# A change to a kernel

A Trainium2 kernel in raw Bass. Each change is traced through the code before it is run; then its result is given, and at the end why.

## The inputs

From the reference program:

~~~python
D_MODEL = 1024
BATCH = 1
SEQ = 512
DEPTH = 1
CONV_DIM = D_MODEL
CONV_KERNEL = 31
SSM_EXPAND = 2
SSM_DIM = SSM_EXPAND * D_MODEL
SSM_HEAD_DIM = 64
SSM_HEADS = SSM_DIM // SSM_HEAD_DIM
SSM_GROUPS = 4
SSM_STATE = 128
SSM_CONV = 4
SSM_CHUNK = 128
SSM_BC = 2 * SSM_GROUPS * SSM_STATE
FFN_DIM = 2816
FFN_CONV = 3
DN_ALPHA = (2 * DEPTH) ** 0.25
DN_BETA = (8 * DEPTH) ** -0.25
LN_EPS = 1e-5
RMS_EPS = 1e-5
IN_SIZES = (2 * CONV_DIM, SSM_DIM, SSM_DIM + SSM_BC, SSM_HEADS, D_MODEL, D_MODEL)
IN_DIM = sum(IN_SIZES)
DEPTH_2 = 2
N_META = 16
MIX_WIDTH = D_MODEL
ATTN_WIDTH = MIX_WIDTH // 2
CONV_WIDTH = MIX_WIDTH - ATTN_WIDTH
HEAD_DIM = 64
N_Q_HEADS = ATTN_WIDTH // HEAD_DIM
N_KV_HEADS = 2
GROUP = N_Q_HEADS // N_KV_HEADS
KV_WIDTH = N_KV_HEADS * HEAD_DIM
CONV_GROUPS = 8
CONV_K = 3
WINDOW = 128
BLOCK = 128
LEAD_PAD = BLOCK - N_META
ROPE_THETA = 500000.0
ROT_DIM = HEAD_DIM // 4
D_FF = 4 * D_MODEL
IN_WIDTH = ATTN_WIDTH + 2 * KV_WIDTH + 3 * CONV_WIDTH
def setup_inputs(seed=0):
    out = dict(first_inputs(seed))
    for name, value in second_inputs(seed + 1).items():
        if name != "x":
            out[name + "_2"] = value
    return out
def setup_inputs(seed=0):
    import zlib
    import numpy as np
    out = dict(_drawn_inputs(seed))
    spreads = {}
    factors = {'conv_dw_b': 4.177,
     'conv_ln_g': 3.74,
     'conv_ln_b': 7.72,
     'ssm_conv_b': 6.191,
     'ssm_d': 6.994,
     'ssm_norm_w': 3.715,
     'ffn_dw_b': 6.411,
     'sinks_2': 8.0}
    for name, (base, spread) in spreads.items():
        noise = np.random.default_rng([zlib.crc32(name.encode()), seed]).standard_normal(out[name].shape)
        drawn = base * np.exp(spread * noise) if base else spread * noise
        out[name] = __import__('jax').numpy.asarray(drawn.astype(out[name].dtype))
    for name, factor in factors.items():
        out[name] = (out[name] * factor).astype(out[name].dtype)
    return out
~~~

## The kernel

This version passes the check below. Parts that the changes do not touch are left out, as marked.

~~~python
import math
from contextlib import ExitStack
import numpy as np
import concourse.bass as bass
from concourse import mybir
F32 = mybir.dt.float32
F32R = mybir.dt.float32r
ALU = mybir.AluOpType
ACT = mybir.ActivationFunctionType
AX_X = mybir.AxisListType.X
P = 128
D = 1024
# ... lines 13 to 32 left out
LAYERS = 2
# ... lines 34 to 56 left out
def make_plan():
# ... lines 58 to 64 left out
    for name, n, nm, nk in first + [(f"{a}_{l}", n, nm, nk) for l in range(LAYERS) for a, n, nm, nk in layer]:
# ... lines 66 to 71 left out
def _place_cols():
    at = 0
    for name, n in [("ln_in_g", KD), ("ln_in_b", KD), ("conv_w", KD * TAPS), ("conv_b", KD), ("conv_ln_g", KD),
                    ("conv_ln_b", KD), ("ssm_w", XBCT * 4), ("ssm_b", XBCT), ("ssm_d", XT), ("ssm_norm", XT),
                    ("ln1_g", KD), ("ln1_b", KD), ("ffn_w", 2 * FT * 3), ("ffn_b", 2 * FT), ("ln2_g", KD),
                    ("ln2_b", KD)] + [(f"{a}_{l}", n) for l in range(LAYERS) for a, n in
# ... lines 78 to 84 left out
CONST1 = {"ident": 0, "ones": 128, "causal": 256, "last": 384}
# ... lines 86 to 88 left out
def build(nc, xT, metaT, wstream, cols_d, heads_d, const1_d, const2_d, acs_d, outT):
    ctx = ExitStack()
    with ctx:
# ... lines 92 to 192 left out
        PS = ctx.enter_context(nc.psum_tensor("PS", [P, 8 * 512], F32))
        def bank(b, n=512, off=0, parts=P):
            return PS[0:parts, b * 512 + off:b * 512 + off + n]
# ... lines 196 to 210 left out
        def span_of(l):
            return Span(l + 1 < LAYERS)
        def first_step(l):
            return 0 if l + 1 < LAYERS else 2
# ... lines 215 to 225 left out
        ident, ones = const1[:, 0:128], const1[:, 128:256]
# ... lines 227 to 238 left out
        def norm_sems(name, what="pe act dve hi lo"):
            return {a: sem(f"{name}_{a}") for a in what.split()}
# ... lines 241 to 272 left out
        norm_sem = {a: norm_sems(a, what) for a, (_, what) in norms.items()}
        def layer_counters(l):
# ... lines 275 to 278 left out
            for a, (nk, _) in norms.items():
                y["n_" + a] = {e: Counter(s, l * (1 if e in ("pe", "std") else nk)) for e, s in norm_sem[a].items()}
            return y
        layers = [layer_counters(l) for l in range(LAYERS)]
# ... lines 283 to 307 left out
        def _(sp):
# ... lines 309 to 329 left out
        def _(pool):
# ... lines 331 to 350 left out
                        nc.gpsimd.tensor_tensor(acc, acc, prod[w][:, :], ALU.add).then_inc(prod_used, 1)
            def add_squares(n, span):
                a = acc2[:, 0:span.n]
                for k in range(1, KD):
                    after(pool, n["sq"], k + 1)
                    nc.gpsimd.drain()
                    nc.gpsimd.tensor_tensor(a, sq3[0][:, 0:span.n] if k == 1 else a, sq3[k % 2][:, 0:span.n], ALU.add
                                            ).then_inc(n["acc"].sem, 2 if k == 1 else 1)
            low(PLAN["ffn_up"].u0 + 1)
            for l, y in enumerate(layers):
                for stage, n, span in ((f"in_{l}", y["n_pre"], every), (f"up0_{l}", y["n_mpre"], span_of(l))):
                    low(PLAN[stage].u0 + 1)
                    add_squares(n, span)
        @block.tensor
        def _(pe):
            def passes(out, wslot, blk, hi, lo, first, last):
                wh, wl = whi[wslot][:, blk * P:(blk + 1) * P], wlo[wslot][:, blk * P:(blk + 1) * P]
                n = len(out)
                for o, h in zip(out, hi):
                    nc.tensor.matmul(o, wh, h, start=first, stop=False)
                for o, h in zip(out, lo):
                    nc.tensor.matmul(o, wh, h, start=False, stop=False)
                for j in range(n):
                    mm = nc.tensor.matmul(out[j], wl, hi[j], start=False, stop=last)
                return mm
            def claim(stage, i, s):
                hold(pe, lo_ready, stage.u0 + s + 1 + 2 * i, "pe")
                hold(pe, psum_free[stage.slot(s)], stage.used(i, s), "pe")
            def tile(stage, hi, lo, width, parts, s, m, ks, base=None, stride=None, first=0):
                slot = stage.slot(s)
                base = slot * 2 * parts if base is None else base
                out = [bank(base + m * parts + h, width) for h in range(parts)]
                for k in ks:
                    cs = [k * (stride or width * parts) + first + h * width for h in range(parts)]
                    mm = passes(out, slot, m * stage.nk + k, [hi[:, c:c + width] for c in cs],
                                [lo[:, c:c + width] for c in cs], k == 0, k == stage.nk - 1)
                if ks[-1] == stage.nk - 1:
                    mm.then_inc(tile0_done if m < stage.nm - 1 else unit_done, 1)
            def linear(stage, hi, lo, width, parts=1, ready=None, together=0, hooks=None, amid=None,
                       end=None, stride=None, first=0, begun=0, behind=0):
                hooks, amid, end = hooks or {}, amid or {}, end or stage.n
                all_k = range(stage.nk)
                def unit(i, s):
                    claim(stage, i, s)
                    for m in range(stage.nm):
                        if m and isinstance(i, int) and 2 * i + s in amid:
                            amid[2 * i + s]()
                        tile(stage, hi, lo, width, parts, s, m, all_k, None, stride, first)
                def early(units, ks):
                    for k in ks:
                        ready(k)
                        for s in units:
                            for m in range(stage.nm):
                                tile(stage, hi, lo, width, parts, s, m, [k], None, stride, first)
                straight = max([2 if ready else 0] + [u + 1 for u in (*hooks, *amid)])
                straight = min(straight + straight % 2, end)
                for u in range(begun, straight):
                    i, s = u // 2, u % 2
                    if ready and u == 0:
                        claim(stage, 0, 0)
                        if together:
                            claim(stage, 0, 1)
                            early((0, 1), range(together))
                        early((0,), range(together, behind or stage.nk))
                        if behind:
                            claim(stage, 0, 1)
                        for k in range(behind, stage.nk if behind else 0):
                            early((0,), [k])
                            early((1,), [k - behind])
                    elif (together or behind) and u == 1:
                        for m in range(stage.nm):
                            tile(stage, hi, lo, width, parts, 1, m, range(together or stage.nk - behind, stage.nk), None,
                                 stride, first)
                    else:
                        unit(i, s)
                    if u in hooks:
                        hooks[u]()
                if straight // 2 < end // 2:
                    with pe.Fori(straight // 2, end // 2) as i:
                        for s in range(2):
# ... lines 431 to 441 stand in the diff
                nc.tensor.matmul(bank(6), ones, acc1[:, :], start=not pe_odd, stop=True).then_inc(n["pe"].sem, 1)
            def normed(n):
                return lambda k: after(pe, n["lo"], k + 1)
            def sum_squares(n, nk, b, span=every):
                after(pe, n["acc"], nk)
                w = span.width
                for h in range(span.parts):
                    mm = nc.tensor.matmul(bank(b + h, w), ones, acc2[:, h * w:(h + 1) * w], start=True, stop=True)
                mm.then_inc(n["pe"].sem, 1)
            def linear2(stage, hi, lo, span, *args, **more):
                linear(stage, hi, lo, span.width, span.parts, *args, **more)
            def unscaled(n, stage, span=every, end=None):
                slot = stage.slot(0)
                def sums():
                    pe.wait_ge(psum_free[slot], stage.used(0, 0) + 1)
                    sum_squares(n, KD, (slot * 2 + 1) * span.parts, span)
                linear2(stage, ahi, alo, span, normed(n), 4, {1: sums}, {2: lambda: after(pe, n["std"], 1)}, end,
                        stride=L, first=span.first)
            def free_banks(stage):
                for k in range(2):
                    pe.wait_ge(psum_free[stage.slot(k)], stage.used(0, k))
# ... lines 463 to 468 stand in the diff
            for k in range(KD):
                after(pe, n_in["lo"], k + 1)
                for stage in pair:
                    tile(stage, ahi, alo, T, 1, 0, 0, [k])
            tile(PLAN["xbc"], ahi, alo, T, 1, 0, 1, range(KD))
            def dt_tokens():
                pe.wait_ge(dt_ready, 2)
                for j, t in enumerate((dtt[6], dtt[5])):
                    for c in range(CHUNKS):
                        mm = nc.tensor.transpose(bank(4, 32, j * 128 + c * 32), t[0:32, c * P:(c + 1) * P],
                                                 const1[0:32, 0:32])
                mm.then_inc(dt_ps, 1)
            def chunk_ends():
                pe.wait_ge(dt_tok, 1)
                nc.tensor.matmul(bank(5, 128), last_row, tok[:, 0:128], start=True, stop=True).then_inc(end_ps, 1)
            linear(PLAN["xbc"], ahi, alo, T, begun=1, hooks={DT_AT - 1: dt_tokens, DT_AT + 1: chunk_ends})
            pe.wait_ge(ends_ok, 1)
            stage = PLAN["z_glu"]
            with pe.Fori(0, GROUPS) as g:
                def z_glu(u, m):
                    if m == 0:
                        claim(stage, 2 * g + u // 2, u % 2)
                    tile(stage, ahi, alo, T, 1, u % 2, m, range(KD), 4 + 2 * stage.slot(u % 2))
                def x_transposes(j):
                    hold(pe, x_ok, g * GP + (j + 1), "pe")
                    hold(pe, xdt_ok, g * GP + max(j - 1, 0), "pe")
                    for c in range(CHUNKS):
                        mm = nc.tensor.transpose(bank(j % 2, P, c * P), x_slot[j % 2][:, c * P:(c + 1) * P], ident)
                    mm.then_inc(xt_ps, 1)
                def head(q):
                    j, hh = q // 2, q % 2
                    if hh == 0:
                        hold(pe, y_ok, g * GP + max(j - 1, 0), "pe")
                    hold(pe, mc_ok, g * GH + (q + 1), "pe")
                    for c in range(CHUNKS):
                        o = PS[64 * hh:64 * hh + 64, (j % 2) * 512 + c * P:(j % 2) * 512 + (c + 1) * P]
                        mm = nc.tensor.matmul(o, xdt[:, c * T + q * 64:c * T + q * 64 + 64],
                                              m_slot[hh][:, c * P:(c + 1) * P], start=True, stop=(c == 0))
                        if c:
                            mm = nc.tensor.matmul(o, st[:, (c - 1) * T + q * 64:(c - 1) * T + q * 64 + 64],
                                                  c_slot[hh][:, c * P:(c + 1) * P], start=False, stop=True)
                    mm.then_inc(y_mm, 1)
                z_glu(0, 0)
                pe.wait_ge(conv4_out, XBCT)
                hold(pe, b_ok, g + 1, "pe")
                hold(pe, st_ok, g, "pe")
                for c in range(CHUNKS - 1):
                    mm = nc.tensor.transpose(bank(2, P, c * P), b_slot[:, c * P:(c + 1) * P], ident)
                mm.then_inc(bt_ps, 1)
                hold(pe, y_ok, g * GP, "pe")
                x_transposes(0)
                x_transposes(1)
                z_glu(0, 1)
                x_transposes(2)
                x_transposes(3)
                hold(pe, cbm_ok, g, "pe")
                for c in range(CHUNKS):
                    mm = nc.tensor.matmul(bank(3, P, c * P), b_slot[:, c * P:(c + 1) * P],
                                          cut(xbc, g * T + (CT0 * T + c * P), P), start=True, stop=True)
                mm.then_inc(cb_ps, 1)
                z_glu(1, 0)
                hold(pe, xds_ok, g + 1, "pe")
                hold(pe, bt_ok, g + 1, "pe")
                for c in range(CHUNKS - 1):
                    mm = nc.tensor.matmul(bank(c), bt_sb[:, c * P:(c + 1) * P], xds[:, c * T:(c + 1) * T],
                                          start=True, stop=True)
                mm.then_inc(st_ps, 1)
                z_glu(1, 1)
                hold(pe, st_ok, g + 1, "pe")
                head(0)
                head(1)
                z_glu(2, 0)
                head(2)
                head(3)
                z_glu(2, 1)
                head(4)
                head(5)
                z_glu(3, 0)
                head(6)
                head(7)
                z_glu(3, 1)
            pe.wait_ge(y_ok, XT)
            def group_sums():
                pe.wait_ge(ysq_sum, XT)
                pe.wait_ge(v_ok, KD)
                for g in range(GROUPS):
# ... lines 555 to 560 stand in the diff
                mean(n_conv, vout_ok)
# ... lines 562 to 571 stand in the diff
                for t in range(2):
                    hold(pe, psum_free[0], (stage.u0 + 1) // 2 + 2 * i + (t - 1), "pe")
                    for s in range(2):
                        slot = stage.slot(s)
                        hold(pe, lo_ready, stage.u0 + 4 * i + (2 * t + s + 1), "pe")
                        for k in range(FT // 2):
                            kk = s * (FT // 2) + k
                            if k in (0, FT // 2 - 2):
                                pe.wait_ge(flo_ok, kk + (FT // 2 - 2 if k == 0 else 2))
# ... lines 581 to 588 stand in the diff
                span, n0 = span_of(l), first_step(l)
                near, far = stage.slot(1) * 4, stage.slot(0) * 4
                def part(u, m, ks=range(KD)):
                    if m == 0 and ks[0] == 0:
                        i, s = (u - 1) // 2, (u - 1) % 2
                        pe.wait_ge(lo_ready, stage.u0 + u + 1)
                        if u == 3:
                            pe.wait_ge(psum_free[stage.slot(1)], stage.used(0, 1) + 1)
                        else:
                            pe.wait_ge(psum_free[stage.slot(s)], stage.used(i, s) + 1)
                    tile(stage, ahi, alo, HALF, 2, u % 2, m, ks, near)
                def swap(j):
                    if j >= 2:
                        after(pe, y["rope_ok"], j - 1)
                    for h in range(2):
                        mm = nc.tensor.matmul(bank(far + 2 * (j % 2) + h, HALF), const2[:, 0:128],
                                              qraw[:, j * L + h * HALF:j * L + (h + 1) * HALF], start=True, stop=True)
                    mm.then_inc(y["swap_ps"].sem, 1)
                pe.wait_ge(psum_free[stage.slot(0)], stage.used(1, 0) + 1)
                pe.wait_ge(const2_in, 16 * (l + 1))
                swap(0)
                swap(1)
                part(3, 0)
                swap(2)
                swap(3)
                part(3, 1)
                swap(4)
                after(pe, y["rope_ok"], 4)
                after(pe, y["vch_ok"], 1)
# ... lines 618 to 623 stand in the diff
                    if n > n0:
                        after(pe, y["sc_ok"], n - n0)
                    k0 = WIN * keys(b)[0]
                    for j in range(4):
                        mm = nc.tensor.matmul(bank(far + j // 2, 256 - k0, (j % 2) * 256 + k0),
                                              qpad[64 * z:64 * z + 64, j * QPAD + b * WIN:j * QPAD + (b + 1) * WIN],
                                              kpad[64 * z:64 * z + 64, b * WIN + k0:(b + 2) * WIN], start=True, stop=True)
                    mm.then_inc(y["sc_ps"].sem, 1)
                def turn_p(n):
                    after(pe, y["p_ok"], n - n0 + 1)
                    if n > n0:
                        after(pe, y["o_ok"], n - n0)
                    else:
                        after(pe, y["v_ok"], 1)
                    if n >= n0 + 3 and n % 2:
                        after(pe, y["ya_ok"], (n - n0) // 2)
                    for kb in keys(n // 2):
                        for j in range(4):
                            mm = nc.tensor.transpose(bank(far + 2 + kb, P, j * P),
                                                     sc[n % 2][:, j * 256 + kb * P:j * 256 + (kb + 1) * P], ident)
                    mm.then_inc(y["pt_ps"].sem, 1)
                def outputs(n):
                    b, z = n // 2, n % 2
                    after(pe, y["pt_ok"], n - n0 + 1)
                    for j in range(4):
                        for kb in keys(b):
                            v0_ = (b + kb) * WIN + 64 * z
                            mm = nc.tensor.matmul(bank(far + 2, 64, j * 64),
                                                  pT[z][:, kb * 512 + j * P:kb * 512 + (j + 1) * P],
                                                  vtok[:, v0_:v0_ + 64], start=(kb == keys(b)[0]), stop=(kb == 1))
                    mm.then_inc(y["o_ps"].sem, 1)
                def turn_y(b):
                    after(pe, y["dg_ok"], b - n0 // 2 + 1)
                    for j in range(4):
                        mm = nc.tensor.matmul(bank(far + 3, P, j * P), y_tok[:, b * 512 + j * P:b * 512 + (j + 1) * P],
                                              diag[b % 2][:, :], start=True, stop=True)
                    mm.then_inc(y["yt_ps"].sem, 1)
                for n in range(STEPS):
                    u, m = 4 + n // 2, n % 2
                    if n > n0:
                        turn_p(n - 1)
                    if n >= n0:
                        scores(n)
                    part(u, m, range(KD // 2))
                    if n > n0:
                        outputs(n - 1)
                    part(u, m, range(KD // 2, 3 * KD // 4))
                    if n >= n0 + 3 and n % 2:
# ... lines 672 to 681 stand in the diff
                    after(pe, y["n_attn" if k < 4 else "n_conv"]["lo"], k % 4 + 1)
# ... lines 683 to 697 stand in the diff
            def split_first(u):
                act.wait_ge(raw_in[u % 2], 16 * (u // 2 + 1))
                nc.scalar.activation(whi[u % 2][:, :], raw[u % 2][:, :], ACT.Copy).then_inc(hi_ready, 1)
            def split_next(stage, i, s):
                if isinstance(i, int) and stage.u0 + 2 * i + s + 2 >= UNITS:
                    hold(act, unit_done, stage.u0 + s + 2 * i + 1, "act")
                    return
                slot = stage.slot(s)
                hold(act, unit_done, stage.u0 + s + 1 + 2 * i, "act")
                hold(act, raw_in[slot], 16 * i + 16 * ((stage.u0 + s) // 2 + 2), "act")
                nc.scalar.activation(whi[slot][:, :], raw[slot][:, :], ACT.Copy).then_inc(hi_ready, 1)
            def evacuate(stage, body, first=0, end=None):
                def unit(i, s):
                    split_next(stage, i, s)
                    body(i, s, stage.slot(s))
                unit_loop(act, stage, unit, first, end)
            def ln_squares(n, src, beside=None, pe_odd=True):
                for k in range(KD):
                    if beside and k in beside:
                        beside[k]()
                    after(act, n["dve"], centred(k, pe_odd))
                    if pe_odd and k % 2 and k > 1:
                        after(act, n["pe"], 1 + k // 2)
                    nc.scalar.activation(sq1[k % 2][:, :], src[:, k * T:(k + 1) * T], ACT.Square).then_inc(n["act"].sem, 1)
            def ln_std(n, pe_odd=True):
                after(act, n["pe"], 2 + (KD // 2 if pe_odd else 0))
                nc.scalar.activation(std[:, 0:T], bank(6), ACT.Sqrt, bias=col("eps5", 0), scale=1.0 / D
                                     ).then_inc(n["act"].sem, 1)
            def ln_out(n, src, g, b, func, dst, hi, tiles=range(KD), pe_odd=True):
                for k in tiles:
                    after(act, n["dve"], summed(pe_odd) + k + 1)
                    nc.scalar.activation(dst(k), src[:, k * T:(k + 1) * T], func, bias=col(b, k), scale=col(g, k))
                    if hi is not None:
                        drain()
                        nc.scalar.activation(hi[:, k * T:(k + 1) * T], dst(k), ACT.Copy).then_inc(n["hi"].sem, 1)
                    else:
                        drain()
                        fold(layers[0]["n_pre"], "mix_pre_0", k)
            def square(n, k, src, span=every):
                if k >= 2:
                    after(act, n["acc"], k - 1)
                dst = sq3[k % 2][:, 0:span.n]
                nc.scalar.activation(dst if src.shape == dst.shape else split2(dst), src, ACT.Square).then_inc(n["sq"].sem, 1)
            def root(n, nk, b, span=every):
                after(act, n["pe"], 1)
                nc.scalar.activation(span.fit(std[:, 0:span.n]), span.psum(b), ACT.Sqrt, bias=col("eps6", 0),
                                     scale=1.0 / (nk * P)).then_inc(n["std"].sem, 1)
            def fold(n, g, k, span=every):
                t = span.of(hres, k)
                nc.scalar.activation(span.of(ahi, k), t, ACT.Copy, scale=col(g, k)).then_inc(n["hi"].sem, 1)
                square(n, k, t, span)
            act.wait_ge(params_in, 48)
            ln_squares(n_in, x_in, {2: lambda: split_first(0), 4: lambda: split_first(1)})
            ln_std(n_in)
            ln_out(n_in, x_in, "ln_in_g", "ln_in_b", ACT.Identity, lambda k: x_in[:, k * T:(k + 1) * T], ahi)
            stage = PLAN["dt"]
            split_next(stage, 0, 0)
            nc.scalar.activation(dtt[0][:, :], bank(0, parts=32), ACT.Identity, bias=heads[:, 0:1]
                                 ).then_inc(psum_free[0], 1)
            def dt_exponential():
                drain()
                nc.scalar.activation(dtt[1][:, :], dtt[0][:, :], ACT.Abs)
                nc.scalar.activation(heads[:, 2:3], heads[:, 1:2], ACT.Exp)
                drain()
                nc.scalar.activation(dtt[2][:, :], dtt[1][:, :], ACT.Exp, scale=-1.0).then_inc(dt_exp, 1)
            stage = PLAN["xbc"]
            def xbc_unit(i, s, slot):
                for m in range(2):
                    k = 4 * i + (2 * s + m)
                    nc.scalar.activation(cut(xbc, 2048 * i + (2 * s + m) * T, T), bank(2 * slot + m), ACT.Identity,
                                         bias=col("ssm_b", k), scale=col("ssm_w", 4 * k + 3)).then_inc(conv4_acc, 1)
                for m in range(2):
                    if m == 0:
                        hold(act, conv4_tap, 2 * i + (s + 1), "act")
                    else:
                        hold(act, psum_free[slot], stage.used(i, s) + 1, "act")
                    tile = cut(xbc, 2048 * i + (2 * s + m) * T, T)
                    nc.scalar.activation(tile, tile, ACT.Silu).then_inc(conv4_out, 1)
            evacuate(stage, xbc_unit, 0, 2)
            dt_exponential()
# ... lines 778 to 802 left out
            with act.Fori(0, GROUPS) as g:
# ... lines 804 to 846 left out
                nc.scalar.activation(rstd[:, 0:1], ident[:, 0:1], ACT.Exp, scale=0.0)
# ... lines 848 to 960 left out
            for l, y in enumerate(layers):
# ... lines 962 to 968 left out
                near, far = stage.slot(1) * 4, stage.slot(0) * 4
                span, n0 = span_of(l), first_step(l)
                for u in range(3):
# ... lines 972 to 979 left out
                    if u == 1:
                        root(y["n_pre"], KD, far + 2)
                split_next(stage, 1, 1)
                after(act, y["v_ps"], 1)
                nc.scalar.activation(vtok[:, P:KPAD], PS[:, (far + 2) * 512:(far + 2) * 512 + NB * P], ACT.Copy
# ... lines 985 to 994 left out
                def turned_p(n):
# ... lines 996 to 999 left out
                    nc.scalar.activation(pT[n % 2][:, k0:1024], PS[:, (far + 2) * 512 + k0:(far + 4) * 512], ACT.Copy
# ... lines 1001 to 1008 left out
                def turned_y(b):
                    after(act, y["yt_ps"], b - n0 // 2 + 1)
                    t0_, skip = max(b * WIN - LEAD, 0), LEAD if b == 0 else 0
                    for j in range(4):
                        o = nc.scalar.activation(ya[:, j * L + t0_:j * L + t0_ + WIN - skip],
                                                 bank(far + 3, WIN - skip, j * P + skip), ACT.Copy,
# ... lines 1015 to 1037 left out
                root(y["n_conv"], 4, near)
# ... lines 1039 to 1066 left out
                for h in range(2):
                    stage = PLAN[f"up{h}_{l}"]
# ... lines 1069 to 1092 left out
                    stage = PLAN[f"down{h}_{l}"]
# ... lines 1094 to 1109 left out
        def _(dve):
# ... lines 1111 to 1484 left out
            for l, y in enumerate(layers):
# ... lines 1486 to 1493 left out
                near, far = stage.slot(1) * 4, stage.slot(0) * 4
# ... lines 1495 to 1504 left out
                def rope(j):
# ... lines 1506 to 1509 left out
                    v.tensor_tensor(split2(rot[:, 0:L]), split2(sin), wide(far + 2 * (j % 2)), ALU.mult)
# ... lines 1511 to 1513 left out
                def c_gate(j):
                    dve.wait_ge(tile0_done, stage.z0 + 4 + j)
                    drain()
                    v.tensor_tensor(split2(cgate[j % 2][:, :]), wide(near), split2(rstd_sq[:, :]), ALU.mult)
                def gated(j):
                    dve.wait_ge(unit_done, stage.u0 + 4 + j)
                    drain()
                    v.tensor_tensor(split2(upad[j % 2][:, 2:2 + L]), wide(near + 2), split2(cgate[j % 2][:, :]), ALU.mult
# ... lines 1522 to 1531 left out
                def b_gate(j):
# ... lines 1533 to 1539 left out
                    v.tensor_tensor(acc, acc, wide(near + 2 * m), ALU.mult).then_inc(y["yc_ok"].sem, 1)
# ... lines 1541 to 1556 left out
                def softmax(n):
# ... lines 1558 to 1565 left out
                    v.scalar_tensor_tensor(s3, PS[:, far * 512:(far + 2) * 512].rearrange("p (j k) -> p j k", j=4)[:, :, k0:256],
# ... lines 1567 to 1578 left out
                def output(n):
# ... lines 1580 to 1588 left out
                    v.tensor_tensor(o3, bank(far + 2, 256).rearrange("p (j n) -> p j n", j=4),
                                    den.unsqueeze(2).to_broadcast([P, 4, 64]), ALU.mult).then_inc(y["o_ok"].sem, 1)
                def token_scale(b):
# ... lines 1592 to 1596 left out
                    v.tensor_scalar(diag[b % 2][:, :], ident, small[:, 56 + b:57 + b], None, ALU.mult
# ... lines 1598 to 1647 left out
                for h in range(2):
                    stage = PLAN[f"up{h}_{l}"]
# ... lines 1650 to 1682 left out
                if l + 1 < LAYERS:
# ... lines 1684 to 1691 left out
def _stream(i):
# ... lines 1693 to 1728 left out
    for l in range(LAYERS):
# ... lines 1730 to 1737 left out
        for h in range(2):
            pairs(f"up{h}_{l}", up[:, h * FFH:(h + 1) * FFH])
            singles(f"down{h}_{l}", down[h * FFH:(h + 1) * FFH])
    return s.reshape(UNITS, P, UNIT)
def _columns(i):
# ... lines 1743 to 1754 left out
    for l in range(LAYERS):
# ... lines 1756 to 1764 left out
def _constants():
# ... lines 1766 to 1772 left out
    cos, sin = np.ones((P, L), np.float32), np.zeros((P, L), np.float32)
# ... lines 1774 to 1814 left out
~~~

## The check

Each version is built for the chip and then run in the instruction-level simulator with its race detector on. The run must end, and the outputs must be finite and agree with the reference within bounds. A version can fail by a data race, a semaphore race, a deadlock, NaN or inf, wrong values, a read of memory that it has not written, or a refusal by the build. The simulator fills memory that was never written with NaN and refuses most reads of bytes that still belong to an earlier tile.

## Change 1, to the kernel above

~~~diff
--- before.py
+++ after.py
@@ -431,11 +431,15 @@
                             unit(i, s)
                 if straight < end and end % 2:
                     unit(end // 2, 0)
+            def spin(turns, b=7):
+                for _ in range(turns):
+                    nc.tensor.matmul(bank(b, 128, 384), ident, ones, start=True, stop=True)
             def mean(n, ready):
                 pe.wait_ge(ready, KD)
                 nc.tensor.matmul(bank(4), ones, acc1[:, :], start=True, stop=True).then_inc(n["pe"].sem, 1)
             def variance(n, pe_odd=True):
                 for k in range(1, KD, 2) if pe_odd else ():
+                    spin(9 if k == 1 else 5)
                     after(pe, n["act"], k + 1)
                     nc.tensor.matmul(bank(6), ones, sq1[1][:, :], start=(k == 1), stop=False).then_inc(n["pe"].sem, 1)
                 after(pe, n["dve"], summed(pe_odd))
@@ -463,6 +467,7 @@
             pe.wait_ge(params_in, 48)
             mean(n_in, xin_ok)
             variance(n_in)
+            spin(30)
             pair = PLAN["dt"], PLAN["xbc"]
             for stage in pair:
                 claim(stage, 0, 0)
@@ -555,6 +560,7 @@
                     mm = nc.tensor.matmul(bank(4 + g), ones, sumsq[:, g * T:(g + 1) * T], start=True, stop=True)
                 mm.then_inc(ss_ps, 1)
             def conv_variance():
+                spin(11)
                 variance(n_conv, False)
             def conv_mean():
                 pe.wait_ge(ss_std, GROUPS)
@@ -562,10 +568,13 @@
             linear(PLAN["gate_b"], ahi, alo, T, amid={2: group_sums})
             linear(PLAN["ssm_out"], yn_hi, yn_lo, T, ready=lambda k: pe.wait_ge(ylo_ok, k + 1), behind=XT // 2)
             linear(PLAN["gate_a"], ahi, alo, T, hooks={1: conv_mean, 2: conv_variance})
+            spin(14)
             linear(PLAN["conv_out"], chi, clo, T, ready=normed(n_conv))
             linear(PLAN["w_o"], mixhi, mixlo, T, ready=lambda k: pe.wait_ge(mixlo_ok, k + 1))
+            spin(7)
             mean(n_1, r1_ok)
             variance(n_1)
+            spin(30)
             linear(PLAN["ffn_up"], ahi, alo, T, ready=normed(n_1), together=4)
             stage = PLAN["ffn_down"]
             with pe.Fori(0, KD // 2) as i:
@@ -581,8 +590,10 @@
                             mm = passes([bank(4 + 2 * t)], slot, k, [fhi[:, kk * T:(kk + 1) * T]],
                                         [flo[:, kk * T:(kk + 1) * T]], kk == 0, kk == FT - 1)
                         mm.then_inc(unit_done, 1)
+            spin(7)
             mean(n_2, r2_ok)
             variance(n_2)
+            spin(30)
             for l, y in enumerate(layers):
                 stage = PLAN[f"in_{l}"]
                 unscaled(y["n_pre"], stage, end=3)
@@ -618,6 +629,7 @@
                 for b in range(NB):
                     mm = nc.tensor.transpose(bank(far + 2 + b // 4, P, (b % 4) * P), vch[:, (b + 1) * P:(b + 2) * P], ident)
                 mm.then_inc(y["v_ps"].sem, 1)
+                spin(18, near)
                 after(pe, y["rope_ok"], 5)
                 def scores(n):
                     b, z = n // 2, n % 2
@@ -672,10 +684,13 @@
                         turn_y((n - 3) // 2)
                     part(u, m, range(3 * KD // 4, KD))
                 turn_p(STEPS - 1)
+                spin(9, far)
                 outputs(STEPS - 1)
                 free_banks(PLAN[f"out_{l}"])
                 sum_squares(y["n_conv"], 4, near)
+                spin(7, far)
                 turn_y(NB - 1)
+                spin(14, far)
                 after(pe, y["n_conv"]["std"], 1)
                 after(pe, y["ya_ok"], NB - n0 // 2)
                 def mixed(k):
@@ -683,15 +698,20 @@
                 stage = PLAN[f"out_{l}"]
                 linear2(stage, ahi, alo, span, mixed, 4, stride=L, first=span.first)
                 up = PLAN[f"up0_{l}"]
+                spin(8)
                 free_banks(up)
                 sum_squares(y["n_post"], KD, 0, span)
+                spin(32)
                 unscaled(y["n_mpre"], up, span)
                 for h in range(2):
                     if h:
                         linear2(PLAN[f"up{h}_{l}"], ahi, alo, span, stride=L, first=span.first)
                     f2lo_ok = y[f"f2lo_ok{h}"]
                     linear2(PLAN[f"down{h}_{l}"], f2hi, f2lo, span, lambda k: after(pe, f2lo_ok, k + 1))
+                spin(8)
                 sum_squares(y["n_mpost"], KD, 0, span)
+                if l + 1 < LAYERS:
+                    spin(32)
         @block.scalar
         def _(act):
             drain = nc.scalar.drain
~~~

### Trace

1. Hunks in order.
- a: new `spin(turns, b=7)`: `turns` matmuls `ident` × `ones` into `bank(b, 128, 384)`, columns 384..511 of bank b, all 128 partitions, `start=True, stop=True`, no wait, no increment.
- b: in `variance`, `spin(9)` or `spin(5)` on bank 7 before each `after(pe, n["act"], k + 1)`.
- c: `spin(30)`, bank 7, after `variance(n_in)`.
- d: `spin(11)`, bank 7, at the head of `conv_variance`.
- e: bank 7: `spin(14)` after gate_a, `spin(7)` after w_o, `spin(30)` after `variance(n_1)`.
- f: bank 7: `spin(7)` after ffn_down, `spin(30)` after `variance(n_2)`.
- g: `spin(18, near)` after the V transposes.
- h: `spin(9, far)`, `spin(7, far)`, `spin(14, far)` in the attention tail.
- i: bank 7: `spin(8)` before `free_banks(up)`, `spin(32)` after `sum_squares(y["n_post"], ...)`, `spin(8)` after the last down stage, `spin(32)` after the final sum when `l + 1 < LAYERS`.

2. Operands. `ident` and `ones` are `const1[:, 0:128]` and `const1[:, 128:256]`, SBUF; `ones` is already a matmul operand in `mean`. The output is 128 fp32 columns inside one bank. The first spin stands after `pe.wait_ge(params_in, 48)` and `mean(n_in, xin_ok)`, so the constants are loaded. No semaphore count changes, so no new deadlock or semaphore race arises. The remaining hazard is that a spin writes a bank that ScalarE or VectorE still reads. The Trainium skill, "PSUM — Partial Sum Buffer", states that a TensorE write and another engine's access to one bank and quadrant collide even at disjoint columns, and that `start=True` clears the written-bits of the whole bank on the quadrants that the matmul writes.

3. Bank map. With `parts=1`, `base = slot * 2`, so `tile` uses banks 0..3; bank 7 appears only through `4 + 2 * stage.slot(u % 2)` plus m in `z_glu` and `bank(4 + g)` with g = 3 in `group_sums`. With `parts=2`, `base = slot * 4` and `bank(base + m * 2 + h)`: slot 0 is banks 0..3, slot 1 is banks 4..7. Bank 7 is slot 1, m = 1, h = 1. A part of width `HALF` (L/2; 512 tokens plus 16 meta give 264) ends before column 384, but it shares the bank.

4. Hunks b and c for `n_in`. Bank 7 has no user yet. The variance group accumulates in `bank(6)` with `start=(k == 1)`; the spin clears only the bits of bank 7, so the sums at k = 3, 5, 7 keep adding. Closed.

5. Hunk d and `spin(14)`. The last reader of bank 7 is the root of the g = 3 group sum. `conv_mean` is hook 1 and holds `pe.wait_ge(ss_std, GROUPS)`; `conv_variance` is hook 2, later in the same stream. Both spins are behind that wait.

6. Rest of e, and f. w_o and ffn_up run with `parts=1` in banks 0..3; ffn_down writes `bank(4 + 2 * t)`, banks 4 and 6; `mean` uses 4, `variance` 6. Bank 7 is idle here. `spin(30)` after `variance(n_2)` precedes the first matmul of `in_0` on the same engine, and that matmul opens its group with `start=True`.

7. Hunk g. `near = stage.slot(1) * 4`. The last write there is `part(3, 1)` into near+2 and near+3; `part(3, 0)` wrote near and near+1. Reader of bank near: `c_gate(j)`, `v.tensor_tensor(split2(cgate...), wide(near), ...)` after `dve.wait_ge(tile0_done, stage.z0 + 4 + j)`. With `gated(j)` waiting `unit_done >= stage.u0 + 4 + j`, j = 0 is unit 3. So `c_gate(0)` reads bank near once `part(3, 0)` is done. Is the spin ordered behind it? TensorE's waits before the spin are `rope_ok` 1, 2, 3 (in `swap(2..4)`), then `after(pe, y["rope_ok"], 4)` and `vch_ok` 1. The wait that officially frees near is in `part(4, 0)`: i = 1, s = 1, `psum_free[stage.slot(1)] >= stage.used(1, 1) + 1`, and it comes after the spin. The spin is safe only if VectorE issues `c_gate(0)` before `rope(3)`; that call order is left out. The spin sits above `after(pe, y["rope_ok"], 5)`. This stays open.

8. Hunk h. `spin(9, far)`: bank far holds scores, read by `softmax(n)` through `PS[:, far * 512:(far + 2) * 512]`. `turn_p(STEPS - 1)` waits `after(pe, y["p_ok"], n - n0 + 1)`, the probabilities of the last step, which come after that read. The last step issues no further scores. `spin(7, far)` and `spin(14, far)` lie later; the concurrent readers use far+2 (`output`), far+3 (`turned_y`) and near (`root(y["n_conv"], 4, near)`). All three are clear.

9. Hunk i, `spin(8)` before `free_banks(up)`. The preceding line is `linear2(stage, ahi, alo, span, mixed, 4, ...)` for `out_l`. TensorE has just incremented `unit_done` for its last unit, and the evacuation of that unit starts then. The wait for both slots, `pe.wait_ge(psum_free[stage.slot(k)], stage.used(0, k))` in `free_banks(up)`, comes after the spin. Does `out_l` use bank 7? `out_l` has 8 output tiles of 128. `_stream` packs `up` as `pairs` and `down` as `singles`; a unit holds nm·nk blocks, and with nk = 8 (`together=4`, `mixed(k)` over 8 tiles) the stage matches `in_l`, where `part(u, m)` takes m = 0, 1. That gives 4 units of 2 tiles. For l = 0, `Span(True)` is the full span with two parts. Slots alternate with s, so one of units 2 and 3 is slot 1 and writes banks 4..7. Nothing after them on TensorE waits for their `psum_free`: `claim` of unit 3 waits only for unit 1, the earlier user of its slot. So the evacuation read of bank 7 by ScalarE or VectorE, for unit 2 or unit 3, is unordered against the spin's write. The plan entry itself is left out; the count rests on nk = 8. This is a bank conflict, whichever parity the slots have. It is also a data overwrite if the width passes 384.

10. `spin(32)` after `sum_squares(y["n_post"], ...)` is behind `free_banks(up)`; the root reads banks 0 and 1. Closed.

11. `spin(8)` after `down1_l`. Down is `singles`, m = 0 only, so for l = 0 banks 0, 1 or 4, 5; there bank 7 was last used by `up1_0`, whose readers produce what `after(pe, f2lo_ok, k + 1)` waits for, and whose slots `claim` waited on; for l = 1 the span has one part, so up and down stay in banks 0..3. The last `spin(32)` follows `after(pe, n["acc"], nk)`. Both hold.

12. Weighing. No wait or count changed, operands are legal, and no accumulation group is open in a spun bank. Two places lack a printed order: `spin(18, near)` against `c_gate(0)`, possible and met first, dependent on unseen VectorE order; and `spin(8)` on bank 7 ahead of `free_banks(up)` in layer 0, where the releasing wait stands one line too late on every schedule. The columns are probably disjoint from the live data, so a detector that tracks bytes alone could let it through, but a bank conflict counts as a race. The forecast is a data race on PSUM.

Verdict before the run: it fails with a data race (chance of passing: 36 in 100).

### Result

The version failed with a data race.

~~~text
PsumBankConflict: PSUM bank conflict (core 0): Activation READ(PS) and the earlier PE WRITE(PS) both use PSUM bank 7, partitions 0-31, and nothing orders them: the earlier instruction is PE instruction #6193 and engine Activation is only synchronized with PE instructions through #6185.
Prior Instruction I-4783 :  PE Matmult out=[dt.float32@PS_set+3968:[[4096, 128], [1, 128]]] in=[dt.float32@const1_49_set+128:[[512, 128], [1, 128]], dt.float32@const1_49_set:[[512, 128], [1, 128]]] start_tensor_calc=True stop_tensor_calc=True tile_size=(128, 128) tile_position=(0, 0) 
Current Instruction I-10736 : ACT Activation wait:S[post_acc]>=6 out=[dt.float32@sq31_145_set:[[528, 128], [1, 528]]] in=[dt.float32@PS_set+3072:[[4096, 128], [512, 2], [1, 264]], 0, 1, 0] func=ActivationFunctionType.Square  update:S[post_sq]++1
~~~

## Trying a fix

Step 9 found this fault. PS+3968 is bank 7, column 384; Activation's Square reads banks 6 and 7 from PS+3072. PE #6193 lies eight past #6185, matching `spin(8)`. A repair must put those matmuls behind both slots' `psum_free` waits, since another bank of `out_0` could still be read.

~~~diff
--- before.py
+++ after.py
@@ -699,6 +699,6 @@
                 linear2(stage, ahi, alo, span, mixed, 4, stride=L, first=span.first)
                 up = PLAN[f"up0_{l}"]
+                free_banks(up)
                 spin(8)
-                free_banks(up)
                 sum_squares(y["n_post"], KD, 0, span)
                 spin(32)
~~~

After `free_banks(up)`, both slots of the out stage have been released, so the spin on bank 7 should follow the Square. No count or wait changes. The remaining risk is a `psum_free` increment in left-out code that does not cover every reader, or a later conflict hidden by this one, such as layer 1's `spin(18, near)`. The down stages use only m = 0, away from bank 7 in either slot, so passing is likely. Chance of passing: 86 in 100.

The patched version passed the check.

The run confirms that spinning below `free_banks(up)` passes the whole check; the patched version was not run on a chip. The patch cures the fault and keeps all eight matmuls. It gives up their overlap with the wait for `psum_free`. That `psum_free` covers every reader, and that the down stages use only m = 0, rested on left-out lines. The try said that the matmuls must stand behind both slots' waits; that is more than the fault needs. By the bank map of step 3, bank 7 belongs to slot 1 alone in `out_0`, so the wait for slot 1's `psum_free` is enough for a spin on bank 7, and a spin on a bank of slot 0 would need only slot 0's wait. Neither form was run.

## Why change 1 failed

The Trainium skill, "PSUM — Partial Sum Buffer", and the message agree on the rule: two engines may not touch one bank and quadrant unordered, even at disjoint columns. Before the change no PE write lay between the last matmul of `out_l` and `free_banks(up)`. On a chip, overlapping accesses raise `PSUM_COLLISION`, and the reader can get wrong data (not run).

The trace in hindsight. Step 9 decided the case. It rested on the left-out plan entry; the read of banks 6 and 7 confirms a two-part m = 1 tile, and the width of 264 confirms step 3 and rules out an overwrite of live columns. The doubt in step 12 about tracking by bytes alone is settled: the detector reports by bank and partitions. Step 7's second suspect, `spin(18, near)` against `c_gate(0)`, rested on left-out VectorE order; the patched version keeps it and the detector did not object. Its "only if" was too strict: the wait for `vch_ok` also stands before that spin, and left-out code could carry the order through it. Steps 8 and 11 also leaned on left-out ScalarE and VectorE lines.

To carry over. When filler matmuls are added on TensorE, find every use of their PSUM bank and check that semaphores order each filler against every access by another engine to a 32-partition quadrant of that bank that the filler writes; unused columns in a bank and quadrant still being read are not free.
